# A change to a kernel

A Trainium2 kernel in raw Bass. Each change is traced through the code before it is run; then its result is given, and at the end why.

## The inputs

From the reference program:

~~~python
D_MODEL = 1024
BATCH = 1
SEQ = 256
DEPTH = 1
N_HEADS = 8
QK_NOPE_DIM = 64
QK_ROPE_DIM = 32
V_HEAD_DIM = 64
Q_LORA_RANK = 256
KV_LORA_RANK = 128
ATTN_WIDTH = N_HEADS * V_HEAD_DIM
CONV_WIDTH = 512
CONV_K = 3
N_BRANCH = 2
BRANCH_WIDTH = 512
D_FF = 2816
N_SUB = 3
ROPE_THETA = 10000.0
Q_BLOCK = 128
EPS = 1e-6
IN_COLS = Q_LORA_RANK + KV_LORA_RANK + QK_ROPE_DIM + 3 * CONV_WIDTH + N_BRANCH * D_MODEL
GRID_W = 64
HEAD_DIM_A = 128
N_Q_HEADS_A = 8
N_KV_HEADS_A = 2
HEAD_DIM_B = 64
N_HEADS_PER_DIL = 4
DIL_PAIRS = ((128, 1), (512, 4), (2048, 16))
N_HEADS_B = N_HEADS_PER_DIL * len(DIL_PAIRS)
BAND_BLOCK = 64
N_REL_BUCKETS = 32
REL_MAX_DIST = 1024
D_FF_2 = 4 * D_MODEL
D_PLE = 256
NORM_EPS = 1e-6
NEG_INF = -1e30
SPLIT_SIZES = (
    N_Q_HEADS_A * HEAD_DIM_A,
    N_KV_HEADS_A * HEAD_DIM_A,
    N_KV_HEADS_A * HEAD_DIM_A,
    N_HEADS_B * HEAD_DIM_B,
    N_HEADS_B * HEAD_DIM_B,
    N_HEADS_B * HEAD_DIM_B,
    D_MODEL,
    D_MODEL,
)
def setup_inputs(seed=0):
    out = dict(first_inputs(seed))
    for name, value in second_inputs(seed + 1).items():
        if name != "x":
            out[name + "_2"] = value
    return out
def setup_inputs(seed=0):
    import zlib
    import numpy as np
    out = dict(_drawn_inputs(seed))
    spreads = {}
    factors = {'b_ada': 2.871,
     'q_a_norm': 8.0,
     'kv_a_norm': 8.0,
     'q_norm_nope': 8.0,
     'k_norm_nope': 8.0,
     'q_norm_rope': 8.0,
     'k_norm_rope': 8.0,
     'norm_mix_g_2': 7.644,
     'b_gate_2': 21.684,
     'q_norm_g_2': 8.0,
     'k_norm_g_2': 8.0,
     'norm_ple_g_2': 200.0,
     'norm_mlp_g_2': 5.835,
     'p_2': 3.428,
     'w_ple_gate_2': 4.888,
     'w_ple_2': 3.437}
    for name, (base, spread) in spreads.items():
        noise = np.random.default_rng([zlib.crc32(name.encode()), seed]).standard_normal(out[name].shape)
        drawn = base * np.exp(spread * noise) if base else spread * noise
        out[name] = __import__('jax').numpy.asarray(drawn.astype(out[name].dtype))
    for name, factor in factors.items():
        out[name] = (out[name] * factor).astype(out[name].dtype)
    return out
~~~

## The kernel

This version passes the check below. Parts that the changes do not touch are left out, as marked.

~~~python
from contextlib import ExitStack
import numpy as np
import concourse.bass as bass
from concourse import mybir
from concourse.alu_op_type import AluOpType as ALU
F32, F32R, I32, BF16 = mybir.dt.float32, mybir.dt.float32r, mybir.dt.int32, mybir.dt.bfloat16
FN = mybir.ActivationFunctionType
AXIS = mybir.AxisListType
NR, NS = 4, 4
U = 2048
D, T, NF, NH1 = 1024, 256, 8, 22
EPS = 1e-6
# ... lines 13 to 16 left out
Z_SCALE = -8192.0
# ... lines 18 to 23 left out
def unit_list():
    def tile(m, k, f):
        return (m, k, 128 * f, 128 * (f + 1))
    def chunks(tiles, n=16):
        return [("w", tiles[i:i + n]) for i in range(0, len(tiles), n)]
    def down(m, n, k0=0):
        return [tile(m, k0 + k, f) for f, ks in down_order(n) for k in ks]
# ... lines 31 to 43 left out
    def nat(m, ranges):
        w = sum(b - a for a, b in ranges)
        ks = U // w
        return [("w", [(m, k, a, b) for k in range(k0, k0 + ks) for a, b in ranges]) for k0 in range(0, 8, ks)]
# ... lines 48 to 51 left out
    ws = ffn_up("w13a", range(8, 22)) + chunks(down("w2a", 22))
    out += mix(ws, ada_pairs(16, 8) + ada_pairs(32, 8) + ada_pairs(24, 8) + ada_pairs(40, 8), ADA_1)
    ws = [("w", [tile("win", k, f) for k in range(8) for f in range(2)]),
# ... lines 55 to 66 left out
    ws = ffn_up("w13b", range(22)) + chunks(down("w2b", 22))
    out += mix(ws, ada_pairs(64, 8), ADA_3)
    ws = nat("win2", [(1024, 1536)]) + nat("win2", [(0, 512)]) + nat("win2", [(512, 1024)])
    ws += nat("win2", [(2304, 2816)]) + nat("win2", [(2816, 3072), (2048, 2304)]) + nat("win2", [(1536, 2048)])
    ws += nat("win2", [(3072, 3584)]) + nat("win2", [(3584, 3840)])
    for f in range(8):
        ws += [("w", [tile("win2", k, 30 + f) for k in range(8)] + [tile("woa", k, f) for k in range(8)])]
    ws += chunks([t for f in range(8) for t in [tile("win2", k, 38 + f) for k in range(8)]
                  + [tile("wob", k, f) for k in range(2)]])
    ws += chunks(down("wout2", 8))
    for half in range(2):
# ... lines 78 to 85 stand in the diff
            ("gates", 6), ("gates", 7)]
ADA_1 = [1, 3, 4, 5, 8, 10, 11, 13, 13, 15, 17, 17, 19, 19, 21, 23]
ADA_2 = [0, 4, 4, 4, 13, 14, 15, 19]
ADA_3 = [5, 6, 9, 17]
# ... lines 90 to 101 stand in the diff
    out, at = {}, 0
# ... lines 103 to 107 left out
OR, NROW = offsets(ROWS)
# ... lines 109 to 117 left out
class Issued:
    def __init__(self, ins):
        self.ins = ins
    def then_inc(self, signal, n):
        if self.ins is not None:
            self.ins.then_inc(signal.sem, n)
# ... lines 124 to 126 left out
    def wait_ge(self, signal, value):
        if self.passed.get(signal.name, 0) < value:
            self.passed[signal.name] = value
            if self.e is not None:
                self.e.wait_ge(signal.sem, value)
    def activation(self, o, i, func=FN.Copy, **kw):
        return Issued(self.e and self.e.activation(o, i, func, **kw))
    def tensor_tensor(self, *a):
        return Issued(self.e and self.e.tensor_tensor(*a))
    def tensor_scalar(self, *a, **kw):
        return Issued(self.e and self.e.tensor_scalar(*a, **kw))
    def scalar_tensor_tensor(self, *a):
        return Issued(self.e and self.e.scalar_tensor_tensor(*a))
# ... lines 140 to 149 left out
    def transpose(self, o, i, ident):
        return Issued(self.e and self.e.transpose(o, i, ident))
    def dma_start(self, o, i):
        return Issued(self.e and self.e.dma_start(o, i))
class Turn:
    def __init__(self, ap, before):
        self.ap, self.before = ap, before
# ... lines 157 to 159 left out
    def take(self):
        assert self.free is not None
        turn, self.free = Turn(self.ap, self.free), None
        turn.buf = self
        return turn
def done(turn, *events):
    turn.buf.free = events
class Ring:
    def __init__(self, bufs):
        self.bufs, self.i = bufs, 0
    def take(self):
        for _ in self.bufs:
            self.i += 1
            b = self.bufs[(self.i - 1) % len(self.bufs)]
            if b.free is not None:
                return b.take()
        raise AssertionError("every piece is held")
class Memory:
    def __init__(self, nc, ctx, wts, xt, c_in, pos, cols_in, rows_in, cons_in, cons2_in, relb, pT, scratch, out):
        self.nc, self.ctx = nc, ctx
        self.wts, self.xt, self.c_in, self.pos = wts, xt, c_in, pos
        self.cols_in, self.rows_in, self.cons_in, self.cons2_in = cols_in, rows_in, cons_in, cons2_in
        self.relb, self.pT, self.scratch, self.out = relb, pT, scratch, out
        def sb(name, shape, dt=F32):
            return ctx.enter_context(nc.sbuf_tensor("sb_" + name, shape, dt))
        self.raw = sb("raw", [128, NR, U])
        self.ring = sb("ring", [128, NS, 2, U], F32R)
# ... lines 187 to 193 left out
        self.junk = sb("junk", [128, 1024], BF16)[:, :]
        self.con = sb("con", [128, NCON])
        self.cols = sb("cols", [128, NC_])
        self.rows = sb("rows", [128, 64])
        self.mod = sb("mod", [128, 72])
        self.acol = sb("acol", [128, 24])
        self.gcol = sb("gcol", [128, 24])
        self.bhalf = sb("bhalf", [128, 16])
        self.acc = sb("acc", [128, T])[:, :]
# ... lines 203 to 209 stand in the diff
        self.nqf = sb("nqf", [128, 2, 8])
        self.kf = sb("kf", [128, 2, 2])
        self.smx = sb("smx", [128, 4, 8])
        self.rt = sb("rt", [128, 4, 2, 32])
        self.posi = sb("posi", [128, 2], I32)
        self.posf = sb("posf", [128, 2])
        self.zb = Ring([Buf(sb(f"zb{i}", [128, 2])[:, :]) for i in range(6)])
        self.tmp = Ring([Buf(sb(f"tmp{i}", [128, 512])[:, :]) for i in range(6)])
        self.tq = Ring([Buf(sb(f"tq{i}", [128, T])[:, :]) for i in range(4)])
        self.banks = [Buf(ctx.enter_context(nc.psum_tensor(f"bank{i}", [128, 512], F32))[:, :]) for i in range(8)]
        self.ident, self.ones = self.kc("ident"), self.kc("ones")
# ... lines 221 to 233 left out
    def cc(self, name, i=0, n=1):
        a = OC[name][0] + i
        return self.cols[:, a:a + n]
    def reg(self, kb, n, dt=None):
        assert kb * 256 + n <= RK * 256
        key = (kb, n, dt)
        if key not in self.regs:
            name = f"R{kb}_{n}" + ("" if dt is None else "r")
            self.regs[key] = self.nc.alloc_sbuf_tensor_at(name, [128, n], dt or F32, offset=self.R0 + kb * 1024)
        return self.regs[key][:, :]
# ... lines 244 to 246 left out
    def hk(self, k):
        return self.h[:, 0, k, 0:T], self.h[:, 1, k, 0:T]
# ... lines 249 to 280 left out
        return self.reg(16, 3072).rearrange("p (h k) -> p h k", h=12)
# ... lines 282 to 287 stand in the diff
    return ap.rearrange("p (h d) -> p h d", h=8)
# ... lines 289 to 292 left out
    def up(self, name, *events, by=1):
        s = self.m.sema(name)
        s.n += by
        for ev in events:
            self.m.events[ev] = (name, s.n)
        self.own = s, s.n
        return s, by
    def at(self, *event):
        if event not in self.m.events:
            assert self.e.e is None, event
            return self.m.sema("early"), 0
        name, n = self.m.events[event]
        return self.m.sema(name), n
    def last(self):
        return self.own
    def turn(self, *turns):
        for t in turns:
            for event in t.before:
                self.e.wait_ge(*self.at(*event))
class Plan:
# ... lines 313 to 324 left out
    def add(self, name, *args):
        self.steps.append((name, args))
# ... lines 327 to 340 left out
    def fill(self, n=1):
        for _ in range(0 if self.hold else n):
            self.piece()
# ... lines 344 to 351 left out
    def flush(self):
        while self.pend:
            self.piece()
# ... lines 355 to 365 left out
        for part in range(self.used * 2 // width, -(-(self.used + n) * 2 // width)):
# ... lines 367 to 372 left out
        before = self.tiles
# ... lines 374 to 381 left out
    def mm(self, n, name, *args):
        self.need(n)
        self.add(name, *args)
        self.went(n)
# ... lines 386 to 395 left out
    def square(self, st, f, permuted=False):
# ... lines 397 to 406 left out
    def token_factor(self, st, on_pool=False):
        bank = self.m.banks[7].take()
        self.add("token_sums", st, bank, self.last_square)
        done(self.last_square, ("sums", st))
        self.add("token_factor", st, bank, on_pool)
        return bank
    def x_norm(self, st, on_pool=False):
        bank = self.token_factor(st, on_pool)
        diag = []
        for i in range(2):
            g = self.m.tq.take()
            self.add("diagonal", st, i, g, on_pool)
            diag.append(g)
        return st, bank, diag
    def norm_rows(self, norm, func=FN.Copy):
        st, bank, diag = norm
        for i, g in enumerate(diag):
            self.add("spread", st, i, bank, g)
            done(g, ("spread", st, i))
        self.add("rbc", st, bank, func)
        done(bank, ("rbc", st))
# ... lines 428 to 442 left out
    def glu2(self, st, bk, j, between=None):
        banks = [bk.take(), bk.take()]
# ... lines 445 to 466 left out
    def down(self, st, bk, n, name):
        banks = {}
        for f, ks in down_order(n):
            if f not in banks:
                banks[f] = bk.take()
            for k in ks:
                self.mm(128, name, st, f, k, n, banks[f])
            if ks[-1] == n - 1:
                yield f, banks[f]
    def residual(self, st, f, bank, nst, permuted=False, shift=None):
# ... lines 477 to 487 left out
        B, tq = m.banks, m.tq
# ... lines 489 to 494 left out
        for _ in range(NR):
# ... lines 496 to 509 left out
        norm = self.x_norm("f1")
# ... lines 511 to 513 left out
        bk = [b.take() for b in B]
# ... lines 515 to 536 left out
        ring = Ring(B[0:7])
# ... lines 538 to 551 left out
        for f, bank in self.down("f1", ring, NH1, "down"):
# ... lines 553 to 555 left out
        B, tq, tmp = m.banks, m.tq, m.tmp
        bk = Ring(B[1:4] + B[5:7] + B[0:1])
        self.add("load_mask")
        def project(name, widths, between=None):
# ... lines 560 to 566 left out
        norm = []
# ... lines 568 to 652 left out
        def run(part, sums_at=None):
# ... lines 654 to 660 left out
        bk, A = Ring([B[2]] + B[4:7]), [B[0], B[3], B[1]]
# ... lines 662 to 712 left out
            def turn(h):
                b, p, pt = A[2].take(), p_b.pop(h), tmp.take()
                self.add("turn_1", h, b, p)
                done(p, ("turn_1", h))
                self.add("turned_1", h, b, pt)
                done(b, ("turned_1", h))
                pt_b[h] = pt
# ... lines 720 to 754 left out
        for f, bank in self.down("m1", bk, 8, "down_1"):
# ... lines 756 to 758 left out
        bk = Ring(m.banks[0:7])
        norm = []
# ... lines 761 to 766 left out
        first = self.glu2("f2", bk, 0, begin)
# ... lines 768 to 781 left out
        for f, bank in self.down("f2", bk, NH1, "down"):
# ... lines 783 to 785 left out
        B, tmp, tq = m.banks, m.tmp, m.tq
        bk = Ring(B[0:4])
        norm, made = [], []
# ... lines 789 to 840 left out
            def turn(n):
                b, p, pt = B[6].take(), p_b.pop(n), tmp.take()
                self.add("turn_p" + name, n, b, p)
                done(p, ("turn_p" + name, n))
                self.add("turned_p" + name, n, b, pt)
                done(b, ("turned_p" + name, n))
                pt_b[n] = pt
# ... lines 848 to 912 left out
        def gate(bank, f):
            q = tq.take()
            self.add("gate2_in", f, bank, q)
            self.add("gate2_tanh", f, q)
            self.fill()
            return q
# ... lines 919 to 945 left out
        for f, bank in self.down("m2", bk, 8, "down_2"):
# ... lines 947 to 952 left out
    def mlp(self):
        m = self.m
        bk, tmp, tq = Ring(m.banks[0:7]), m.tmp, m.tq
        self.add("load_p")
        for half in range(2):
            for f in range(0, 16, 2):
# ... lines 959 to 972 left out
                if half == 0 and f == 0:
                    norm = self.x_norm("ml")
                if half == 1 and f == 0:
                    self.add("p_hi")
                    self.fill()
# ... lines 978 to 984 stand in the diff
                self.add("residual_3", half, f, q)
                done(q, ("x", ("ml", half), f))
# ... lines 987 to 1047 stand in the diff
        yield
        for i in (1, 0, 2, 3):
            if 0 <= n - i < 8:
                stages[i](n - i)
class Sync(Program):
# ... lines 1053 to 1060 left out
    def load_c(self):
        m, e = self.m, self.e
        e.dma_start(m.reg(52, 1024)[0:1, :], m.c_in[0:1, :]).then_inc(*self.up("c_in", ("c",), by=16))
    def load_con(self):
        m, e = self.m, self.e
        e.dma_start(m.con[:, :], m.cons_in[:, :]).then_inc(*self.up("con_in", ("con",), by=16))
    def load_x(self):
        m, e = self.m, self.e
        e.dma_start(m.x[:, 0:4, :], m.xt[:, 0:4, :]).then_inc(*self.up("x0_in", ("x_in", 0), by=16))
# ... lines 1070 to 1091 left out
    def load_tables(self):
# ... lines 1093 to 1102 left out
        e.dma_start(m.reg(50, 128), m.relb[:, :]).then_inc(*self.up("rel_in", ("rel",), by=16))
    def bias_store(self):
# ... lines 1105 to 1107 left out
        e.dma_start(dst, m.reg(51, 512)[0:12, :].unsqueeze(1).to_broadcast([12, 64, 512])).then_inc(
            *self.up("scratch_out", ("scratch",), by=16))
    def load_bias(self, t):
# ... lines 1111 to 1116 left out
        rows = m.scratch[:, 0:64 * 764].rearrange("h (m w) -> m h w", w=764)
        for i in range(2):
            s = 255 - 2 * t - i
            e.dma_start(m.bias()[64 * i:64 * i + 64, :, :], rows[:, :, s:s + 256]).then_inc(
                *self.up(f"bias{i}_in", ("bias", t, i), by=16))
    def load_p(self):
# ... lines 1123 to 1133 stand in the diff
        e.wait_ge(*self.at("out", 1))
        e.wait_ge(*self.at("scratch"))
class Tensor(Program):
    def run(self):
        steps = {"spread_c": self.spread_c, "token_sums": self.token_sums, "spread": self.spread, "up": self.up_tile,
                 "up2": self.up2, "down": self.down, "down_1": self.down_1, "down_2": self.down_2,
                 "down_3": self.down_3, "project": self.project, "c_sums": self.c_sums, "queries": self.queries,
                 "keys": self.keys, "turn_heads": self.turn_heads, "scores_1": self.scores_1, "turn_1": self.turn_1,
                 "pv_1": self.pv_1, "branch": self.branch, "bias_table": self.bias_table, "natural": self.natural,
# ... lines 1143 to 1149 stand in the diff
                steps[name](*args)
    def weights(self, n):
        m, e = self.m, self.e
        if self.cur is None:
            self.cur, self.used = self.w, 0
        s, a = self.cur % NS, self.used
        width = m.widths[m.wunits[self.cur]]
        for part in range(a * 2 // width, -(-(a + n) * 2 // width)):
            e.wait_ge(*self.at("lo", self.cur, part))
        return m.ring[:, s, 0, a:a + n], m.ring[:, s, 1, a:a + n]
    def went(self, ins, n, *events):
        self.used += n
        if self.used == self.m.widths[self.m.wunits[self.cur]]:
            events += (("used", self.cur),)
            self.cur, self.w = None, self.w + 1
        if events:
            ins.then_inc(*self.up("products", *events))
    def product(self, o, w, x, start, stop):
        e = self.e
        e.matmul(o, w[0], x[0], start, False)
        e.matmul(o, w[0], x[1], False, False)
        return e.matmul(o, w[1], x[0], False, stop)
    def tile(self, o, x, start, stop, *events):
        w = self.weights(128)
        self.went(self.product(o, w, x, start, stop), 128, *events)
# ... lines 1175 to 1211 left out
    def down(self, st, f, k, n, bank):
        e = self.e
        if k == 0:
            self.turn(bank)
        e.wait_ge(*self.at("hid", st, k))
        self.tile(bank.ap[:, 0:T], self.m.pair(2 * k), k == 0, k == n - 1, *([("down", st, f)] if k == n - 1 else []))
# ... lines 1218 to 1229 left out
        self.tile(bank.ap[:, 0:T], self.m.pair(2 * k), k == 0, k == n - 1, *([("down", st, f)] if k == n - 1 else []))
# ... lines 1231 to 1235 left out
        self.tile(bank.ap[:, 0:T], self.m.hid2(k), k == 0, k == n - 1, *([("down", half, f)] if k == n - 1 else []))
# ... lines 1237 to 1243 left out
        ins = self.product(banks[i].ap[0:n, 0:T + 2], w, self.m.hk2(k), k == 0, k == 7)
# ... lines 1245 to 1318 left out
        for part in range(2):
# ... lines 1320 to 1391 left out
    def scores_b(self, n, *banks):
# ... lines 1393 to 1398 left out
        for g in range(3):
            i = 2 * g + a
            for side, b in enumerate(banks):
# ... lines 1402 to 1404 left out
                ins = e.matmul(o, m.QB()[rows, i, 128 * t:128 * t + 128], k, g == 0, True)
        ins.then_inc(*self.up("scoresB_ready", ("scores_B", n)))
    def turn_pb(self, n, b, p):
# ... lines 1408 to 1410 left out
        for i in range(4):
            ins = e.transpose(b.ap[:, 128 * i:128 * i + 128], p.ap[:, 128 * i:128 * i + 128], m.ident)
        ins.then_inc(*self.up("pB_turned", ("turn_pB", n)))
    def pv_b(self, n, o_bank, pts):
# ... lines 1415 to 1422 left out
        for i in range(4):
            v = m.vB(i if i < 2 else t)
            for side, pt in enumerate(pts):
                s = 2 * a + side + (0 if i < 2 else 4 * (i - 1))
                ins = e.matmul(o_bank.ap[64 * side:64 * side + 64, c:c + 128], v[:, 64 * s:64 * s + 64],
# ... lines 1428 to 1447 left out
    def up_3(self, half, f, k, i, bank):
        e = self.e
        if k == 0 and i == 0:
            self.turn(bank)
# ... lines 1452 to 1478 stand in the diff
        i = 8 * SUB[st] + f
        return m.acol[:, i:i + 1]
    return m.cc({"m2": "mix_g", "ml": "mlp_g", "pl": "ple_g"}[st], f)
def hx_tiles(m, st, f, permuted):
    src, (hi, lo) = m.x[:, f, :], m.hk(f)
    return (perm(src), classes(hi), classes(lo)) if permuted else (src, hi, lo)
B_PARTS = {"kB0": [("k", 0, 4)], "kqB": [("k", 4, 2), ("q", 4, 2)], "qB0": [("q", 0, 4)]}
class Scalar(Program):
    def run(self):
        steps = {"hi": self.hi, "silu_c": self.silu_c, "square_0": self.square_0, "rbc": self.rbc, "h_hi": self.h_hi,
# ... lines 1489 to 1497 left out
                 "vA_out": self.va_out, "qA_square": self.qa_square, "turned_2": self.turned_2, "exp_A": self.exp_a,
# ... lines 1499 to 1505 stand in the diff
                steps[name](*args)
    def hi(self, i, w):
        m, e = self.m, self.e
        e.wait_ge(*self.at("unit", i))
        if w >= NS:
            e.wait_ge(*self.at("used", w - NS))
        for p in range(2):
            a, b = m.half(w, p)
            e.activation(m.ring[:, w % NS, 0, a:b], m.raw[:, i % NR, a:b]).then_inc(
                *self.up("weights_hi", ("hi", w, p)))
    def silu_c(self, i, bank):
        m, e = self.m, self.e
        e.wait_ge(*self.at("spread_c", i))
        e.activation(m.csil[:, 512 * i:512 * i + 512], bank.ap, FN.Silu).then_inc(*self.up("c_silu", ("csil", i)))
    def square_0(self, f):
        m, e = self.m, self.e
        e.wait_ge(*self.at("x_in", f // 4))
        e.activation(m.reg(36 + f, 256), m.x[:, f, :], FN.Square).then_inc(*self.up("squares", ("square", "f1", f)))
    def square(self, st, f, b, permuted):
        m, e = self.m, self.e
        e.wait_ge(*self.at("x", X_OF[st], f))
# ... lines 1527 to 1535 left out
    def rbc(self, st, bank, func):
# ... lines 1537 to 1545 left out
    def hx_hi(self, st, f, permuted):
        m, e = self.m, self.e
        src, hi, _ = hx_tiles(m, st, f, permuted)
# ... lines 1549 to 1551 left out
        e.activation(hi, src, scale=gain_of(m, st, f)).then_inc(*self.up("h_hi", ("hx_hi", st, f)))
# ... lines 1553 to 1609 left out
        e.activation(xs.ap, xs.ap, FN.Identity, bias=zx.ap[:, 0:1]).then_inc(*self.up("conv_xs", ("conv_xs", i)))
# ... lines 1611 to 1646 left out
        e.activation(m.v1(t), v_b.ap, scale=m.nf[:, 0, 2 + t:3 + t]).then_inc(*self.up("qkv_out", ("v_out", t)))
# ... lines 1648 to 1700 left out
        e.activation(s.ap, s.ap, FN.Silu, bias=zb.ap[:, 0:1]).then_inc(*self.up("silu", ("gate_silu", st, j)))
# ... lines 1702 to 1751 left out
        at = 0
        for kind, _, n in B_PARTS[what]:
# ... lines 1754 to 1767 left out
        e.activation(p.ap, s.ap, FN.Exp, scale=-1.0, bias=m[:, 2:3], accum_out=m[:, 4:5]).then_inc(
            *self.up("exp", ("exp_B", n)))
# ... lines 1770 to 1780 left out
    def gate2_tanh(self, f, q):
# ... lines 1782 to 1784 left out
        e.activation(q.ap, q.ap, FN.Tanh, scale=0.5, bias=m.bhalf[:, f:f + 1]).then_inc(
# ... lines 1786 to 1790 left out
    def relu(self, half, f, bank, a):
# ... lines 1792 to 1794 left out
        e.activation(a.ap, bank.ap, FN.Relu).then_inc(*self.up("relu", ("relu", half, f)))
# ... lines 1796 to 1801 left out
    def p_hi(self):
# ... lines 1803 to 1825 stand in the diff
    return (m.qnat(t) if n == 0 else m.knat(t))[:, :, 0:64], 64
class Elementwise(Program):
    def tt(self, o, a, b, op, *events):
        self.e.tensor_tensor(o, a, b, op).then_inc(*self.up(self.steps_done, *events))
    def ts(self, o, a, s1, op0, s2=None, op1=None, *events):
        if op1 is None:
            self.e.tensor_scalar(o, a, s1, None, op0).then_inc(*self.up(self.steps_done, *events))
        else:
            self.e.tensor_scalar(o, a, s1, s2, op0, op1).then_inc(*self.up(self.steps_done, *events))
    def rope(self, o, x, C, S, n, half, w, a, b, read, ready):
        e = self.e
        size, shape = n * w * 2 * half, [128, n, w, half]
        def part(ap, i):
# ... lines 1839 to 1841 left out
        def rows(ap):
# ... lines 1843 to 1849 left out
    def diagonal_of(self, st, i, g, s):
# ... lines 1851 to 1854 left out
        e.tensor_scalar(g.ap[:, 0:128], m.ident, m.nst[:, 1, i:i + 1], 1.0 / s, ALU.mult, ALU.mult).then_inc(
            *self.up("diagonal_" + self.steps_done, ("diagonal", st, i)))
class Vector(Elementwise):
    steps_done = "vector_own"
    def run(self):
        steps = {"ada": self.ada, "lo": self.lo, "sum_squares_0": self.sum_squares_0, "sum_squares": self.sum_squares,
# ... lines 1861 to 1875 left out
                 "biased_B": self.biased_b, "normal_B": self.normal_b, "o_lo_B": self.o_lo_b,
# ... lines 1877 to 1885 stand in the diff
                steps[name](*args)
# ... lines 1887 to 1897 left out
    def lo(self, i, w, p):
# ... lines 1899 to 1901 left out
        e.tensor_tensor(m.ring[:, w % NS, 1, a:b], m.raw[:, i % NR, a:b], m.ring[:, w % NS, 0, a:b].bitcast(F32),
                        ALU.subtract).then_inc(*self.up("weights_lo", ("lo", w, p)))
    def sum_squares_0(self, f):
        m, e = self.m, self.e
        e.wait_ge(*self.at("square", "f1", f))
# ... lines 1907 to 1915 left out
    def token_factor(self, st, bank, on_pool):
# ... lines 1917 to 1924 left out
    def rsqrt(self, v, z, a, event):
# ... lines 1926 to 1958 left out
        hi, lo = m.hk(k)
# ... lines 1960 to 1969 left out
        hi, lo = self.m.pair(2 * j)
# ... lines 1971 to 1978 left out
        e.tensor_copy(m.posf[:, :], m.posi[:, :]).then_inc(*self.up("vector_own"))
# ... lines 1980 to 1989 left out
        for _ in range(4):
# ... lines 1991 to 1996 left out
            e.scalar_tensor_tensor(r, n, -p, r if i else ang, ALU.mult, ALU.add).then_inc(*self.up("vector_own"))
# ... lines 1998 to 2016 left out
            e.scalar_tensor_tensor(S[:, :, 0:16], t3(s), -1.0, w2, ALU.mult, ALU.mult).then_inc(*self.up("vector_own"))
# ... lines 2018 to 2032 left out
        src, hi, lo = hx_tiles(m, st, f, permuted)
# ... lines 2034 to 2064 left out
        hi, lo = self.m.pair(16 + 2 * i)
# ... lines 2066 to 2108 left out
        hi, lo = self.m.pair(2 * n)
# ... lines 2110 to 2115 left out
        e.tensor_tensor(q.ap, bank.ap[:, 0:T], m.rbc, ALU.mult).then_inc(*self.up("gate_in", ("gate_in", f, i)))
# ... lines 2117 to 2187 left out
        hi, lo = self.m.pair(28 + 2 * hp)
        e.wait_ge(*self.at("o_hi_1", hp))
        e.tensor_tensor(lo, bank.ap[:, 0:T], hi.bitcast(F32), ALU.subtract).then_inc(*self.up("o_lo", ("o_1", hp)))
    def gated(self, f, bank, g):
        e = self.e
        self.turn(g)
        e.wait_ge(*self.at("gate", f, 1))
        e.wait_ge(*self.at("branch", f))
        e.scalar_tensor_tensor(g.ap, self.m.gates1(f), 1.0, bank.ap, ALU.add, ALU.mult).then_inc(
            *self.up("gated", ("gated", f)))
# ... lines 2198 to 2204 left out
        hi, lo = self.m.pair(8 + 2 * f)
# ... lines 2206 to 2329 left out
        hi, lo = self.m.pair(2 * h)
# ... lines 2331 to 2366 left out
        e.tensor_tensor(q.ap, bank.ap[:, 0:T], m.rbc, ALU.mult).then_inc(*self.up("gate_in", ("gate2_in", f)))
# ... lines 2368 to 2383 left out
    def sum_lo_2(self, f, p):
        e = self.e
        hi, lo = self.m.pair(2 * f)
# ... lines 2387 to 2405 left out
    def p_lo(self):
        m, e = self.m, self.e
        hi, lo = m.p_pair()
        e.wait_ge(*self.at("p_hi"))
        e.tensor_tensor(lo, m.reg(32, 512), hi.bitcast(F32), ALU.subtract).then_inc(*self.up("p_lo", ("p_lo",)))
    def down_scaled(self, half, f, bank, q):
        m, e = self.m, self.e
        self.turn(q)
        e.wait_ge(*self.at("rbc", "ml"))
        e.wait_ge(*self.at("down", half, f))
        e.tensor_tensor(q.ap, bank.ap[:, 0:T], m.rbc, ALU.mult).then_inc(
            *self.up("down_scaled", ("down_scaled", half, f)))
    def residual_3(self, half, f, q):
        m, e = self.m, self.e
        e.wait_ge(*self.at("down_scaled", half, f))
# ... lines 2421 to 2457 stand in the diff
        steps = {"token_factor": self.token_factor, "diagonal": self.diagonal, "c_factors": self.c_factors}
# ... lines 2459 to 2461 left out
    def rsqrt(self, v, z, a, event):
# ... lines 2463 to 2473 left out
    def token_factor(self, st, bank, on_pool):
        m, e = self.m, self.e
        if on_pool:
            e.wait_ge(*self.at("variance", st))
            self.rsqrt(m.nst[:, 0, :], m.nst[:, 1, :], m.nst[:, 2, :], ("factor", st))
# ... lines 2479 to 2560 left out
def host_layout(v):
# ... lines 2562 to 2576 left out
    at = 0
    for _, blocks in units:
# ... lines 2579 to 2585 left out
    def col(a):
        return a.reshape(-1, 128).T
    ones = np.ones(64, f)
    cols = {
# ... lines 2590 to 2598 stand in the diff
    def feat(a):
        return np.ascontiguousarray(a.T.reshape(-1, 128, a.shape[0]).transpose(1, 0, 2))
# ... lines 2601 to 2606 left out
def kernel(**inputs):
# ... lines 2608 to 2611 left out
    args = [nc.dram_tensor(n, a.shape, mybir.dt.from_np(a.dtype), kind="ExternalInput").ap() for n, a in arrays.items()]
    args.append(nc.dram_tensor("scratch", (12, 64 * 768), F32, kind="Internal").ap())
    args.append(nc.dram_tensor("out", (2, 128, D), F32, kind="ExternalOutput").ap())
# ... lines 2615 to 2617 left out
~~~

## The check

Each version is built for the chip and then run in the instruction-level simulator with its race detector on. The run must end, and the outputs must be finite and agree with the reference within bounds. A version can fail by a data race, a semaphore race, a deadlock, NaN or inf, wrong values, a read of memory that it has not written, or a refusal by the build. The simulator fills memory that was never written with NaN and refuses most reads of bytes that still belong to an earlier tile.

## Change 1, to the kernel above

~~~diff
--- before.py
+++ after.py
@@ -78,8 +78,8 @@
         for f in range(0, 16, 2):
             ws += [("w", [tile("ff1", k, 16 * half + f + i) for k in range(8) for i in range(2)])]
         ws += chunks(down("ff2", 16, 16 * half))
-    ws += chunks([t for f in range(8) for t in [tile("wple", k, f) for k in range(2)]
-                  + [tile("wpg", k, f) for k in range(8)]])
+    for a in (0, 512):
+        ws += [("w", [("wple", k, a, a + 512) for k in range(2)])] + nat("wpg", [(a, a + 512)])
     return out + ws
 M1_ORDER = [("conv_in", 1), ("conv_in", 0), ("qkv", 0), ("conv_out", 0), ("conv_in", 2), ("conv_in", 3),
             ("conv_out", 2), ("gates", 1), ("gates", 2), ("gates", 0), ("gates", 3), ("gates", 4), ("gates", 5),
@@ -90,12 +90,13 @@
 PACE, AHEAD, KEEP = 4, 3, 2
 TAKE_AFTER = (1, 2, 3)
 SUMS_AT = (1, 3)
+PLE_PARTS = [(0, 0, 512, 2), (1, 0, 512, 2), (0, 512, 1024, 3), (1, 512, 768, 3), (1, 768, 1024, 4)]
 STEP_1, STEP_A, STEP_B = 7, 11, 12
 HEADS_AT, KEYS_AT, ATTENTION_AT = (17, 20), 34, 42
 TURN_K, TURN_Q, TURN_B = (20, 10), (13, 7), (3, 10)
 COLS = [("b_ada", 72), ("norm_w", 24), ("q_a", 2), ("kv_a", 1), ("wq", 1), ("wk", 1), ("conv", 12), ("b_gate", 16),
-        ("mix_g", 8), ("mlp_g", 8), ("ple_g", 8), ("fin_g", 8)]
-ROWS = [("q_rope", 32), ("k_rope", 32), ("q_g", 128), ("k_g", 128)]
+        ("mix_g", 8), ("mlp_g", 8), ("ple_g", 8)]
+ROWS = [("q_rope", 32), ("k_rope", 32), ("q_g", 128), ("k_g", 128), ("fin_g", 1024)]
 CONS = [("ident", 128), ("ones", 128), ("invn", 4), ("invh", 48), ("invf", 16)]
 CONS2 = [("mask", 256), ("axc", 256), ("axs", 256), ("onehot", 512), ("band", 512)]
 def offsets(table):
@@ -203,7 +204,7 @@
         self.rbc = sb("rbc", [128, T])[:, :]
         self.st_v, self.st_z, self.st_a = (sb(n, [128, 48])[:, :] for n in ("st_v", "st_z", "st_a"))
         self.nst = sb("nst", [128, 3, 2])
-        self.finw = sb("finw", [128, 8])
+        self.fst = sb("fst", [128, 2, 8])
         self.rc = sb("rc", [128, 3, 2])
         self.wqk = sb("wqk", [128, 2])
         self.nf = sb("nf", [128, 2, 4])
@@ -282,6 +283,12 @@
     def hid2(self, k):
         w = self.reg(2 * (k // 2 * 2), 1024, F32R)[:, 512 * (k % 2):512 * (k % 2) + 512]
         return w[:, 0:T], w[:, T:2 * T]
+    def xn(self, t):
+        return self.reg(38 + 4 * t, 1024)
+    def result(self, t):
+        return self.reg(8 + 4 * t, 1024)
+    def fin_row(self):
+        return self.reg(46, 1024)
     def p_pair(self):
         return self.reg(34, 512, F32R), self.reg(36, 512, F32R)
 def by_head(ap):
@@ -978,7 +985,7 @@
                     self.add("p_lo")
                 if half == 0 and f == 2:
                     self.norm_rows(norm, FN.Square)
-            for f, bank in self.down(half, bk, 16, "down_3"):
+            for f, bank in self.down(half, Ring(m.banks[0:4]) if half else bk, 16, "down_3"):
                 q = tq.take()
                 self.add("down_scaled", half, f, bank, q)
                 done(bank, ("down_scaled", half, f))
@@ -987,61 +994,72 @@
                 if half:
                     self.hold = f >= 6
                     self.hx("pl", f)
-                    self.square("pl", f)
                     self.hold = False
+                    if f == 1:
+                        self.x_banks = [b.take() for b in m.banks[4:8]]
+                    if f:
+                        self.turn_x(f - 1)
+    def turn_x(self, f):
+        for t in range(2):
+            self.add("turn_x", f, t, self.x_banks[f // 4 * 2 + t])
+        if f % 4 == 3:
+            for t in range(2):
+                b = self.x_banks[f // 4 * 2 + t]
+                self.add("x_square", t, f // 4, b)
+                self.add("x_out", t, f // 4, b)
+                done(b, ("x_out", t, f // 4), ("x_square", t, f // 4))
     def ple(self):
         m = self.m
-        B, tq = m.banks, m.tq
-        bk = Ring(B[0:4])
-        turned = [[B[4].take(), B[5].take()], [B[6].take(), None]]
+        B, tmp = m.banks, m.tmp
+        def embed(c):
+            banks = [b.take() for b in (B[0:2], B[4:6])[c]]
+            for k in range(2):
+                self.mm(512, "embed", c, k, banks)
+            return banks
+        def gated(n, e_bank, g_bank):
+            q = tmp.take()
+            self.add("ple_tanh", n, g_bank, q)
+            self.add("ple_gated", n, e_bank, q)
+            self.add("residual_4", n, q)
+            done(q, ("residual_4", n))
+        first = embed(0)
+        self.turn_x(NF - 1)
+        self.add("ple_factor")
         self.add("final_gain")
-        def product(f, between=None):
-            bank = bk.take()
-            for k in range(2):
-                self.mm(128, "embed", f, k, bank)
-            for k in range(8):
-                self.mm(128, "embed_gate", f, k, bank)
-                if between:
-                    between(k)
-            return bank
-        def gate(f, bank):
-            q = tq.take()
-            self.add("ple_in", f, bank, q)
-            self.add("ple_tanh", f, q)
-            return q
-        def evac(f, bank, q):
-            self.fill()
-            self.add("ple_gated", f, bank, q)
-            done(bank, ("ple_gated", f))
-            self.add("residual_4", f, q)
-            done(q, ("x", "pl", f))
-            self.square("fi", f)
-            self.add("final_scaled", f)
-        def turn(f):
-            for t in range(2):
-                self.add("turn_out", f, t, turned[f // 4][t])
-        first = product(0)
-        norm = self.x_norm("pl")
-        second = product(1)
-        third = product(2, lambda k: self.norm_rows(norm) if k == 0 else None)
-        firsts = [first, second, third]
-        gates = [gate(f, b) for f, b in enumerate(firsts)]
-        for f in range(3):
-            evac(f, firsts[f], gates[f])
-        for f in range(3, NF):
-            bank = product(f)
-            for i in ((), (0, 1, 2), (3,), (4,), (5,))[f - 3]:
-                turn(i)
-            evac(f, bank, gate(f, bank))
-            if f == 3:
-                bk = Ring(B[0:3])
-                turned[1][1] = B[3].take()
-        turn(6)
-        self.token_factor("fi")
-        turn(7)
-        for i in range(2):
-            self.add("final", i, turned)
-            self.add("store", i)
+        gates = [b.take() for b in B[2:4]]
+        for k in range(8):
+            self.mm(512, "embed_gate", k, gates)
+        for t in range(2):
+            gated(t, first[t], gates[t])
+            done(gates[t], ("ple_tanh", t))
+            self.add("final_square", t)
+            self.add("final_scaled", t)
+        second = embed(1)
+        gates = [b.take() for b in B[6:8] + B[2:3]]
+        self.need(U)
+        self.flush()
+        for k in range(8):
+            self.add("last_gate", 2, k, gates[0])
+        gated(2, second[0], gates[0])
+        self.add("final_square", 2)
+        self.add("final_scaled", 2)
+        for k in range(8):
+            self.add("last_gate", 3, k, gates[1])
+        gated(3, second[1], gates[1])
+        self.add("final_square", 3)
+        self.add("final_factor", 0)
+        for k in range(8):
+            self.add("last_gate", 4, k, gates[2])
+        gated(4, second[1], gates[2])
+        self.add("final", 0)
+        self.add("store", 0)
+        self.add("final_square", 4)
+        self.add("final_factor", 1)
+        self.add("final", 1)
+        self.add("store", 1)
+        self.went(U)
+        self.need(U)
+        self.went(U)
         self.add("end")
 def in_steps(*stages):
     for n in range(11):
@@ -1123,11 +1141,15 @@
         m, e = self.m, self.e
         e.wait_ge(*self.at("x", "m2", 7))
         e.dma_start(m.reg(32, 512), m.pT[:, :]).then_inc(*self.up("p_in", ("p",), by=16))
+        a, b = OR["fin_g"]
+        e.dma_start(m.fin_row(), m.rows_in[0:1, a:b].to_broadcast([128, 1024])).then_inc(
+            *self.up("gain_in", ("fin_row",), by=16))
     def store(self, i):
         m, e = self.m, self.e
         e.wait_ge(*self.at("final_low", i))
-        e.wait_ge(*self.at("final_high", i))
-        e.dma_start(m.out[i, :, :], m.reg(8 + 4 * i, 1024)).then_inc(*self.up(f"out{i}_out", ("out", i), by=16))
+        if i:
+            e.wait_ge(*self.at("final_high", i))
+        e.dma_start(m.out[i, :, :], m.result(i)).then_inc(*self.up(f"out{i}_out", ("out", i), by=16))
     def end(self):
         e = self.e
         e.wait_ge(*self.at("out", 0))
@@ -1143,7 +1165,8 @@
                  "turn_2": self.turn_2, "scores_A": self.scores_a, "turn_pA": self.turn_pa, "pv_A": self.pv_a,
                  "scores_B": self.scores_b, "turn_pB": self.turn_pb, "pv_B": self.pv_b, "gate_a": self.gate_a,
                  "out_a": self.out_a, "gate_b": self.gate_b, "out_b": self.out_b, "up_3": self.up_3,
-                 "embed": self.embed, "embed_gate": self.embed_gate, "turn_out": self.turn_out}
+                 "embed": self.embed, "embed_gate": self.embed_gate, "turn_x": self.turn_x,
+                 "last_gate": self.last_gate}
         self.w, self.cur, self.used = 0, None, 0
         for name, args in self.plan.steps:
             if name in steps:
@@ -1452,27 +1475,50 @@
         e.wait_ge(*self.at("h", "ml", k))
         self.tile(bank.ap[:, T * i:T * i + T], self.m.hk(k), k == 0 and i == 0, k == 7,
                   *([("up_3", half, f)] if k == 7 and i == 1 else []))
-    def embed(self, f, k, bank):
-        m, e = self.m, self.e
+    def embed(self, c, k, banks):
+        m, e = self.m, self.e
+        if k == 0:
+            self.turn(*banks)
+        e.wait_ge(*self.at("p_lo"))
+        w = self.weights(512)
+        for t in range(2):
+            p = [a[:, T * k + 128 * t:T * k + 128 * t + 128] for a in m.p_pair()]
+            ins = self.product(banks[t].ap, p, w, k == 0, k == 1)
+        self.went(ins, 512, *([("embed", c)] if k == 1 else []))
+    def embed_gate(self, k, banks):
+        m, e = self.m, self.e
+        if k == 0:
+            self.turn(*banks)
+        e.wait_ge(*self.at("h", "pl", k))
+        w = self.weights(512)
+        for t in range(2):
+            h = [a[:, 128 * t:128 * t + 128] for a in m.hk(k)]
+            ins = self.product(banks[t].ap, h, w, k == 0, k == 7)
+        self.went(ins, 512, *([("ple", 0), ("ple", 1)] if k == 7 else []))
+    def last_gate(self, n, k, bank):
+        m, e = self.m, self.e
+        t, a, b, _ = PLE_PARTS[n]
         if k == 0:
             self.turn(bank)
-        e.wait_ge(*self.at("p_lo"))
-        ph, pl = m.p_pair()
-        self.tile(bank.ap[:, T:2 * T], (ph[:, T * k:T * k + T], pl[:, T * k:T * k + T]), k == 0, k == 1)
-    def embed_gate(self, f, k, bank):
-        e = self.e
-        e.wait_ge(*self.at("h", "pl", k))
-        self.tile(bank.ap[:, 0:T], self.m.hk(k), False, k == 7, *([("embed", f)] if k == 7 else []))
-    def turn_out(self, f, t, b):
+        w = self.w + k // 4
+        for part in range(2):
+            e.wait_ge(*self.at("lo", w, part))
+        c = 512 * (k % 4) + a - 512
+        ws = [m.ring[:, w % NS, i, c:c + b - a] for i in range(2)]
+        h = [x[:, 128 * t:128 * t + 128] for x in m.hk(k)]
+        ins = self.product(bank.ap[:, a - 512:b - 512], h, ws, k == 0, k == 7)
+        if k == 7:
+            ins.then_inc(*self.up("products", ("ple", n)))
+    def turn_x(self, f, t, b):
         m, e = self.m, self.e
         if f % 4 == 0:
             self.turn(b)
-        e.wait_ge(*self.at("final_scaled", f))
+        e.wait_ge(*self.at("x", ("ml", 1), f))
         c = 128 * (f % 4)
-        e.transpose(b.ap[:, c:c + 128], m.reg(f, 256)[:, 128 * t:128 * t + 128], m.ident).then_inc(
-            *self.up("out_turned", ("turn_out", f, t)))
-X_OF = {"m1": "f1", "f2": "m1", "m2": "f2", "ml": "m2", "pl": ("ml", 1), "fi": "pl"}
-NORM_BEFORE = {"m1": "f1", "f2": "m1", "m2": "f2", "ml": "m2", "pl": "ml", "fi": "pl"}
+        e.transpose(b.ap[:, c:c + 128], m.x[:, f, 128 * t:128 * t + 128], m.ident).then_inc(
+            *self.up("x_turned", ("turn_x", f, t)))
+X_OF = {"m1": "f1", "f2": "m1", "m2": "f2", "ml": "m2", "pl": ("ml", 1)}
+NORM_BEFORE = {"m1": "f1", "f2": "m1", "m2": "f2", "ml": "m2"}
 SUB = {"f1": 0, "m1": 1, "f2": 2}
 def gain_of(m, st, f):
     if st in ("m1", "f2"):
@@ -1499,7 +1545,8 @@
                  "turned_pA": self.turned_pa, "o_hi_A": self.o_hi_a, "B_out": self.b_out, "vB_out": self.vb_out,
                  "exp_B": self.exp_b, "turned_pB": self.turned_pb, "o_hi_B": self.o_hi_b,
                  "gate2_tanh": self.gate2_tanh, "sum_hi_2": self.sum_hi_2, "relu": self.relu, "hid2_hi": self.hid2_hi,
-                 "p_hi": self.p_hi, "ple_tanh": self.ple_tanh, "final_scaled": self.final_scaled,
+                 "p_hi": self.p_hi, "ple_tanh": self.ple_tanh, "x_square": self.x_square, "x_out": self.x_out,
+                 "final_square": self.final_square,
                  "final": self.final}
         for name, args in self.plan.steps:
             if name in steps:
@@ -1803,23 +1850,44 @@
         m, e = self.m, self.e
         e.wait_ge(*self.at("p"))
         e.activation(m.p_pair()[0], m.reg(32, 512)).then_inc(*self.up("p_hi", ("p_hi",)))
-    def ple_tanh(self, f, q):
-        e = self.e
-        e.wait_ge(*self.at("ple_in", f))
-        e.activation(q.ap, q.ap, FN.Tanh, scale=0.5).then_inc(*self.up("gate_tanh", ("ple_tanh", f)))
-    def final_scaled(self, f):
-        m, e = self.m, self.e
-        if f < 7:
-            e.wait_ge(*self.at("final_gain"))
-            e.wait_ge(*self.at("x", "pl", f))
-            e.activation(m.reg(f, 256), m.x[:, f, :], scale=m.finw[:, f:f + 1]).then_inc(
-                *self.up("final_scaled", ("final_scaled", f)))
-    def final(self, i, turned):
-        m, e = self.m, self.e
-        e.wait_ge(*self.at("factor", "fi"))
-        e.wait_ge(*self.at("turn_out", 7, 1))
-        e.activation(m.reg(8 + 4 * i, 1024)[:, 0:512], turned[0][i].ap, scale=m.nst[:, 1, i:i + 1]).then_inc(
-            *self.up("final_low", ("final_low", i)))
+    def x_square(self, t, h, b):
+        m, e = self.m, self.e
+        e.wait_ge(*self.at("turn_x", 4 * h + 3, t))
+        if h:
+            e.wait_ge(*self.at("x_square", t, 0))
+        e.activation(m.junk[:, 512 * t:512 * t + 512], b.ap, FN.Square, accum_out=m.fst[:, t, h:h + 1]).then_inc(
+            *self.up("squares", ("x_square", t, h)))
+    def x_out(self, t, h, b):
+        m, e = self.m, self.e
+        e.activation(m.xn(t)[:, 512 * h:512 * h + 512], b.ap).then_inc(*self.up("x_out", ("x_out", t, h)))
+    def ple_tanh(self, n, bank, q):
+        m, e = self.m, self.e
+        t, a, b, _ = PLE_PARTS[n]
+        self.turn(q)
+        e.wait_ge(*self.at("ple_factor"))
+        e.wait_ge(*self.at("ple", n))
+        e.activation(q.ap[:, 0:b - a], bank.ap[:, a % 512:a % 512 + b - a], FN.Tanh, scale=m.fst[:, t, 6:7]).then_inc(
+            *self.up("gate_tanh", ("ple_tanh", n)))
+    def final_square(self, n):
+        m, e = self.m, self.e
+        t, a, b, c = PLE_PARTS[n]
+        e.wait_ge(*self.at("residual_4", n))
+        if n < 2:
+            e.wait_ge(*self.at("x_square", n, 1))
+        else:
+            e.wait_ge(*self.at("final_square", n - 2))
+        j = 512 * (n % 2)
+        e.activation(m.junk[:, j:j + b - a], m.xn(t)[:, a:b], FN.Square, accum_out=m.fst[:, t, c:c + 1]).then_inc(
+            *self.up("squares", ("final_square", n)))
+    def final(self, t):
+        m, e = self.m, self.e
+        n = 512 if t else 1024
+        e.wait_ge(*self.at("final_scaled", t))
+        if t == 0:
+            e.wait_ge(*self.at("final_scaled", 2))
+        e.wait_ge(*self.at("final_factor", t))
+        o = m.result(t)[:, 0:n]
+        e.activation(o, o, scale=m.nst[:, 1, t:t + 1]).then_inc(*self.up("final_low", ("final_low", t)))
 def head_part(m, n, t):
     if n == 1:
         return by_head(m.qrs()[:, 256 * t:256 * t + 256]), 32
@@ -1877,9 +1945,9 @@
                  "gate2_in": self.gate2_in, "gated_a": self.gated_a, "gated_b": self.gated_b, "sum_2": self.sum_2,
                  "sum_lo_2": self.sum_lo_2, "residual_2": self.residual_2, "relu_square": self.relu_square,
                  "hid2_lo": self.hid2_lo, "p_lo": self.p_lo, "down_scaled": self.down_scaled,
-                 "residual_3": self.residual_3, "final_gain": self.final_gain, "ple_in": self.ple_in,
+                 "residual_3": self.residual_3, "final_gain": self.final_gain, "ple_factor": self.ple_factor,
                  "ple_gated": self.ple_gated, "residual_4": self.residual_4, "final_scaled": self.final_scaled,
-                 "final": self.final}
+                 "final_factor": self.final_factor, "final": self.final}
         self.junk_done = None
         for name, args in self.plan.steps:
             if name in steps:
@@ -2421,37 +2489,71 @@
         e.tensor_tensor(m.x[:, f, :], m.x[:, f, :], q.ap, ALU.add).then_inc(*self.up("x", ("x", ("ml", half), f)))
     def final_gain(self):
         m, e = self.m, self.e
-        e.tensor_scalar(m.finw[:, :], m.cc("fin_g", 0, 8), 1.0 / Z_SCALE, None, ALU.mult).then_inc(
-            *self.up("final_gain", ("final_gain",)))
-    def ple_in(self, f, bank, q):
-        m, e = self.m, self.e
-        self.turn(q)
-        e.wait_ge(*self.at("rbc", "pl"))
-        e.wait_ge(*self.at("embed", f))
-        e.tensor_tensor(q.ap, bank.ap[:, 0:T], m.rbc, ALU.mult).then_inc(*self.up("gate_in", ("ple_in", f)))
-    def ple_gated(self, f, bank, q):
-        e = self.e
-        e.wait_ge(*self.at("ple_tanh", f))
-        e.scalar_tensor_tensor(q.ap, q.ap, 1.0, bank.ap[:, T:2 * T], ALU.add, ALU.mult).then_inc(
-            *self.up("gated", ("ple_gated", f)))
-    def residual_4(self, f, q):
-        m, e = self.m, self.e
-        e.wait_ge(*self.at("ple_gated", f))
-        e.scalar_tensor_tensor(m.x[:, f, :], q.ap, 0.5, m.x[:, f, :], ALU.mult, ALU.add).then_inc(
-            *self.up("x", ("x", "pl", f)))
-    def final_scaled(self, f):
-        m, e = self.m, self.e
-        if f == 7:
+        e.wait_ge(*self.at("fin_row"))
+        self.ts(m.fin_row(), m.fin_row(), 1.0 / Z_SCALE, ALU.mult, None, None, ("final_gain",))
+    def ple_factor(self):
+        m, e = self.m, self.e
+        v, z, a = m.nst[:, 0, :], m.nst[:, 1, :], m.nst[:, 2, :]
+        for t in range(2):
+            for h in range(2):
+                e.wait_ge(*self.at("x_square", t, h))
+        self.tt(v, m.fst[:, :, 0], m.fst[:, :, 1], ALU.add)
+        e.wait_ge(*self.last())
+        self.ts(v, v, 1.0 / D, ALU.mult, EPS, ALU.add)
+        e.wait_ge(*self.last())
+        self.rsqrt(v, z, a, ("factor", "pl"))
+        e.wait_ge(*self.last())
+        self.ts(m.fst[:, :, 6], z, 0.5 / Z_SCALE, ALU.mult, None, None, ("ple_factor",))
+    def ple_gated(self, n, bank, q):
+        e = self.e
+        t, a, b, _ = PLE_PARTS[n]
+        e.wait_ge(*self.at("embed", a // 512))
+        e.wait_ge(*self.at("ple_tanh", n))
+        o = q.ap[:, 0:b - a]
+        e.scalar_tensor_tensor(o, o, 1.0, bank.ap[:, a % 512:a % 512 + b - a], ALU.add, ALU.mult).then_inc(
+            *self.up("gated", ("ple_gated", n)))
+    def residual_4(self, n, q):
+        m, e = self.m, self.e
+        t, a, b, _ = PLE_PARTS[n]
+        x = m.xn(t)[:, a:b]
+        e.wait_ge(*self.at("x_out", t, a // 512))
+        e.wait_ge(*self.at("ple_gated", n))
+        e.scalar_tensor_tensor(x, q.ap[:, 0:b - a], 0.5, x, ALU.mult, ALU.add).then_inc(
+            *self.up("x", ("residual_4", n)))
+    def final_scaled(self, n):
+        m, e = self.m, self.e
+        t, a, b, _ = PLE_PARTS[n]
+        e.wait_ge(*self.at("final_gain"))
+        e.wait_ge(*self.at("residual_4", n))
+        e.tensor_tensor(m.result(t)[:, a:b], m.xn(t)[:, a:b], m.fin_row()[:, a:b], ALU.mult).then_inc(
+            *self.up("last_scaled", ("final_scaled", n)))
+    def final_factor(self, t):
+        m, e = self.m, self.e
+        f, (v, z, a) = m.fst[:, t, :], (m.nst[:, i, t:t + 1] for i in range(3))
+        e.wait_ge(*self.at("ple_factor"))
+        e.wait_ge(*self.at("final_square", t))
+        if t == 0:
+            self.ts(f[:, 5:6], f[:, 2:3], 1.0 / D, ALU.mult, EPS, ALU.add)
+        else:
+            e.wait_ge(*self.at("final_square", 3))
+            self.tt(f[:, 5:6], f[:, 2:3], f[:, 3:4], ALU.add)
+            e.wait_ge(*self.last())
+            self.ts(f[:, 5:6], f[:, 5:6], 1.0 / D, ALU.mult, EPS, ALU.add)
+        e.wait_ge(*self.last())
+        e.wait_ge(*self.at("final_square", 4 if t else 2))
+        c = PLE_PARTS[4 if t else 2][3]
+        e.scalar_tensor_tensor(v, f[:, c:c + 1], 1.0 / D, f[:, 5:6], ALU.mult, ALU.add).then_inc(
+            *self.up("vector_own"))
+        e.wait_ge(*self.last())
+        self.rsqrt(v, z, a, ("final_factor", t))
+    def final(self, t):
+        m, e = self.m, self.e
+        if t:
             e.wait_ge(*self.at("final_gain"))
-            e.wait_ge(*self.at("x", "pl", f))
-            e.tensor_scalar(m.reg(f, 256), m.x[:, f, :], m.finw[:, f:f + 1], None, ALU.mult).then_inc(
-                *self.up("last_scaled", ("final_scaled", f)))
-    def final(self, i, turned):
-        m, e = self.m, self.e
-        e.wait_ge(*self.at("factor", "fi"))
-        e.wait_ge(*self.at("turn_out", 7, 1))
-        e.tensor_scalar(m.reg(8 + 4 * i, 1024)[:, 512:1024], turned[1][i].ap, m.nst[:, 1, i:i + 1], None,
-                        ALU.mult).then_inc(*self.up("final_high", ("final_high", i)))
+            e.wait_ge(*self.at("final_factor", t))
+            e.scalar_tensor_tensor(m.result(t)[:, 512:1024], m.xn(t)[:, 512:1024], m.nst[:, 1, t:t + 1],
+                                   m.fin_row()[:, 512:1024], ALU.mult, ALU.mult).then_inc(
+                *self.up("final_high", ("final_high", t)))
 class Gpsimd(Elementwise):
     steps_done = "pool_own"
     def run(self):
@@ -2590,9 +2692,9 @@
         "b_ada": col(v["b_ada"]), "norm_w": col(v["norm_w"]), "q_a": col(v["q_a_norm"]), "kv_a": col(v["kv_a_norm"]),
         "wq": col(np.concatenate([v["q_norm_nope"][0], ones])), "wk": col(np.concatenate([v["k_norm_nope"][0], ones])),
         "conv": col(v["conv_w"]), "b_gate": col(v["b_gate_2"]), "mix_g": col(v["norm_mix_g_2"]),
-        "mlp_g": col(v["norm_mlp_g_2"]), "ple_g": col(v["norm_ple_g_2"]), "fin_g": col(v["final_norm_g_2"]),
+        "mlp_g": col(v["norm_mlp_g_2"]), "ple_g": col(v["norm_ple_g_2"]),
     }
-    rows = [v["q_norm_rope"], v["k_norm_rope"], v["q_norm_g_2"], v["k_norm_g_2"]]
+    rows = [v["q_norm_rope"], v["k_norm_rope"], v["q_norm_g_2"], v["k_norm_g_2"], v["final_norm_g_2"]]
     rel = np.zeros((128, 128), f)
     rel[0:32, 0:12] = v["rel_bias_2"]
     one, two = host_constants()
~~~

### Trace

1. The diff, in its order.
   - `unit_list`: the tail becomes, for a = 0 and 512, one `wple` unit (2 x 512 = 1024 columns) and two `wpg` units (4 x 512 = 2048).
   - Tables: `PLE_PARTS` appears, and `fin_g` moves from `COLS` to `ROWS`.
   - Memory: `finw` becomes `fst` [128,2,8]. `xn(t)` is at kb 38 and 42, `result(t)` at 8 and 12, `fin_row` at 46.
   - Plan: half 1 of `down_3` uses banks 0-3, and x is transposed into banks 4-7. `ple` is rewritten token-major in five parts.
   - Sync: a `gain_in` DMA is added, and `store(0)` drops its `final_high` wait.
   - Tensor: `embed` and `embed_gate` are rewritten; `last_gate` and `turn_x` are new.
   - Scalar and Vector: squares, copies, tanh, factors and final scaling change. The host row gains `final_norm_g_2`.

2. Regions. `hid2` covers kb 0 to 31 (k=15 lies in `reg(28)`). p is at 32-33, its pair at 34-37, `xn` at 38-45 and `fin_row` at 46-49. These are disjoint. `reg(52,1024)` already exists, so the bound assertion holds. `result` at 8-15 overlays `hid2` k=4..7. Its first writer, `final_scaled(0)`, waits on `residual_4`, then `ple_tanh`, then ("ple",0), a matmul after all `down_3` matmuls. TensorE matmuls complete in program order, so the reads are over.

3. The `fin_row` DMA follows `wait_ge(*self.at("x", "m2", 7))`, the last residual of the mixer. Earlier users of kb 46-49 are mostly left out. `final_gain` waits for ("fin_row",), which counts 16 on its own semaphore. Its call fills `s2` and `op1` with None and then the event, matching `ts`.

4. Weights. For `embed` the width is 1024: k=0 waits part 0, and k=1 has a=512 and waits part 1. After both, `used` is 1024 and the unit ends. For `embed_gate` the width is 2048: k=0,1 wait part 0, k=2,3 wait part 1, and k=4 opens the next unit. Layout `(k, a, a+512)` gives column 512*(k%4), as read. The product has stationary p or h [128,128] and moving weights [128,512] into one 2 KiB bank, giving tokens by features. The three cross terms remain hi·hi, hi·lo and lo·hi. Shapes are legal.

5. `last_gate` never calls Tensor's `went`. Call the six units W..W+5. After `embed(1)` the cursor is W+4. Part 2 reads W+4 for k<4 and W+5 for k>=4; parts 3 and 4 read the same slots again. Could reuse clobber them? No later unit exists. For part 3, c = 512*(k%4), 256 wide; for part 4, c = 512*(k%4)+256, ending at 2048 for k=7. Right columns.

6. Is W+5 split before `last_gate` needs it? If its `lo` came later in Vector's order than `ple_gated(2)`, everything would hang. The plan calls `self.need(U)` and then `self.flush()`, which issues pieces `while self.pend`. Slot (W+5)%4 is that of W+1, whose `went` was planned in `embed_gate` k=3, so it is available. Whether W+5 has entered `pend` depends on lines left out.

7. Banks. Half 1 down rings over 0-3; `down_1` also had four banks. How many `down_order(16)` opens at once is left out. At f=1 banks 4-7 are taken. Bank 7 was freed by `done(bank, ("rbc", st))`; the freeing after `relu` is left out. `turn_x(f-1)` writes 4,5 for f-1 of 0..3 and 6,7 for 4..7. Each transpose waits ("x", ("ml",1), f). For f-1=3, `x_square(0,0)` waits `turn_x(3,0)`, so all four transposes into that bank are complete. `x_out` follows on the same engine and only reads the bank.

8. Bank reuse. `embed(0)` takes 0,1 after `down_scaled`, and its gates take 2,3. `embed(1)` takes 4,5, waiting for `x_out` and `x_square` of h=0. The last gates take 6, 7 and 2; 6 and 7 wait on h=1 copies, and 2 on ("ple_tanh",0). Parts 3 and 4 write different gate banks (7 and 2), so ScalarE reading 7 does not meet TensorE writing 2. Embed bank 5 serves both, read by Vector at columns 0:256 and 256:512. No bank is shared by two engines unordered.

9. Norm values. `ple_factor` waits all four `x_square`, adds columns 0 and 1, divides by D, adds EPS, and runs `rsqrt` into `nst[:,1,:]` in Z_SCALE units. Column 6 = z*0.5/Z_SCALE, equal to the old division by s in `diagonal` and tanh scale 0.5. The gate matmul uses unnormalised gained x, so a per-token scale is correct. Here tokens are partitions, so a [128,1] scale is legal.

10. Second norm. t=0 uses columns 2 and 3 (parts 0 and 2); t=1 uses 2, 3 and 4 (parts 1, 3 and 4). v = f[c]/D + f5, with f5 carrying EPS once. Waits cover squares 0,2 and 1,3,4. Each dependent Vector step has `wait_ge(*self.last())`, needed because the DRAIN does not protect same-engine read-after-write. `fst` column 5 is written before it is read.

11. `junk`. `x_square(t,1)` waits (t,0). `final_square` 0 and 1 wait (0,1) and (1,1), 2 waits 0, 3 waits 1, and 4 waits 2 (j=0 for both). Halves never overlap unordered. `tmp` pieces: `ple_tanh` takes the turn, `ple_gated` waits for it, `residual_4` waits for that and releases the piece.

12. Output. `result(0)` gets both halves from parts 0 and 2; Scalar `final(0)` waits both and scales 1024 columns, so `store(0)` needs only `final_low`. `result(1)` low comes from part 1 and Scalar. Its high half comes from Vector after `final_factor(1)`, which waits squares 3 and 4 and hence those residuals. `store(1)` waits both.

13. Removed items. `NORM_BEFORE` loses "pl" and "fi", while `hx("pl")` remains. `hx_hi` prints only `X_OF`-like data and `gain_of`; its waits are left out. The removed `square` calls for "pl" and "fi" are the natural users of that table. `nst` was last read by the "ml" diagonals, and Vector waited ("rbc","ml"), which follows them.

14. Order cycles. Tensor: embed(0), turn_x(7), gates, embed(1), last gates. Scalar: x_square, tanh 0, square 0, and so on. Vector: ple_factor, gain, gated 0 onwards. `final_factor(0)` needs square 2, already queued on Scalar before it. No printed cycle.

15. No fault follows from the printed lines. The riskiest new access is `last_gate` reading W+5 outside normal accounting, closed by `self.need(U)` and `self.flush()` with the explicit `lo` waits. The hidden planner and bank counts leave some risk of deadlock or build refusal. The forecast is a pass.

Verdict before the run: it passes the check (chance of passing: 79 in 100).

### Result

The version passed the check. It also gave the right result on a Trainium2 chip.

## Why change 1 passed

A near version failed with a data race:

~~~text
PsumBankConflict: PSUM bank conflict (core 0): Activation READ(bank7) and the earlier PE WRITE(bank7) both use PSUM bank 7, partitions 0-31, and nothing orders them: the earlier instruction is PE instruction #7570 and engine Activation is only synchronized with PE instructions through #7551.
Prior Instruction I-8964 :  PE Matmult out=[dt.float32@bank7_set+256:[[512, 128], [1, 256]]] in=[dt.float32r@sb_ring_set+5376:[[16384, 128], [1, 256]], dt.float32r@sb_h_set+1676:[[4128, 128], [1, 128]]] start_tensor_calc=False stop_tensor_calc=False tile_size=(128, 128) tile_position=(0, 0) 
[cut]
~~~

From that version to this one:

~~~diff
--- before.py
+++ after.py
@@ -1032,8 +1032,9 @@
         for t in range(2):
             gated(t, first[t], gates[t])
+            done(gates[t], ("ple_tanh", t))
             self.add("final_square", t)
             self.add("final_scaled", t)
         second = embed(1)
-        gates = [b.take() for b in B[6:8]]
+        gates = [b.take() for b in B[6:8] + B[2:3]]
         self.need(U)
         self.flush()
@@ -1049,6 +1050,6 @@
         self.add("final_factor", 0)
         for k in range(8):
-            self.add("last_gate", 4, k, gates[1])
-        gated(4, second[1], gates[1])
+            self.add("last_gate", 4, k, gates[2])
+        gated(4, second[1], gates[2])
         self.add("final", 0)
         self.add("store", 0)
@@ -1498,5 +1499,5 @@
         m, e = self.m, self.e
         t, a, b, _ = PLE_PARTS[n]
-        if k == 0 and n != 4:
+        if k == 0:
             self.turn(bank)
         w = self.w + k // 4
@@ -1506,5 +1507,5 @@
         ws = [m.ring[:, w % NS, i, c:c + b - a] for i in range(2)]
         h = [x[:, 128 * t:128 * t + 128] for x in m.hk(k)]
-        ins = self.product(bank.ap[:, a - 512:b - 512], h, ws, k == 0 and n != 4, k == 7)
+        ins = self.product(bank.ap[:, a - 512:b - 512], h, ws, k == 0, k == 7)
         if k == 7:
             ins.then_inc(*self.up("products", ("ple", n)))
~~~

Parts 3 and 4 of `PLE_PARTS` are columns 512 to 768 and 768 to 1024 of token block 1, the two halves of its upper 512 columns. The risk is their gate banks. After part 3's matmuls, ScalarE's `ple_tanh` reads its bank while TensorE goes straight on to part 4, with nothing making it wait.

In the near version both parts used `gates[1]`, bank 7, and `n != 4` skipped `self.turn(bank)` for part 4. The message shows this: a Matmult into `bank7_set+256`, 256 columns, `start_tensor_calc=False`, against an Activation READ of bank 7. That read is likely part 3's tanh; the message does not name it beyond the engine. The columns are disjoint, but the Trainium skill's PSUM page makes the unit of conflict bank times quadrant, not address.

In the passing version part 4 takes `gates[2]`, which `B[6:8] + B[2:3]` makes bank 2. Its last reader is `ple_tanh` of part 0. `done(gates[t], ("ple_tanh", t))` records that event, and `self.turn(bank)` at k == 0 waits for it. In a bank of its own part 4 uses the plain start flag `k == 0`; in the shared bank that flag would have cleared the written bits of the whole bank, though not part 3's finished data, and the near version avoided it with `n != 4`.

The trace in hindsight. The forecast was right. Step 8 decided it: banks 7 and 2 for parts 3 and 4, and bank 2 waiting on ("ple_tanh", 0), is exactly what separates this version from the near one. Step 13 has one false phrase: "`hx_hi` prints only `X_OF`-like data and `gain_of`"; its printed lines use `hx_tiles` and `gain_of`, and `X_OF` stands in the printed wait of `square`. The pass settles the doubts of step 6 (whether the last unit is split in time), step 7 (how many banks `down_order(16)` opens, and the freeing after `relu`), step 3 (earlier users of kb 46 to 49) and step 13 (the left-out waits of `hx_hi`). All four rested on left-out lines.

To carry over. When a matmul output is split into parts that different engines write and read in turn, check that a part still being read and the part being written lie in different PSUM banks (or at least different quadrants), and that the reused bank's first matmul waits for its last reader; disjoint columns of one bank and quadrant do not suffice.
